# A change to a kernel

A Trainium2 kernel in raw Bass. Each change is traced through the code before it is run; then its result is given, and at the end why.

## The inputs

From the reference program:

~~~python
D_MODEL = 1024
BATCH = 1
SEQ = 1024
DEPTH = 2
GRID_W = 64
CTX_LEN = 256
D_MIX = D_MODEL
GROUP_W = D_MIX // 4
A_HEADS = 4
A_DV = GROUP_W // A_HEADS
A_DK = A_DV // 2
B_HEADS = 4
B_DH = GROUP_W // B_HEADS
CONV_W = 3
C_HEADS = 4
C_DV = GROUP_W // C_HEADS
C_DK = C_DV // 2
GLA_RANK = 16
GLA_TAU = 16.0
D_HEADS = 4
D_KV = 2
D_GROUP = D_HEADS // D_KV
D_HD = GROUP_W // D_HEADS
WINDOW = 128
BLOCK = 128
CHUNK = 64
ROPE_THETA = 10000.0
EPS = 1e-6
F32 = jnp.float32
SPLIT_SIZES = (
    A_HEADS * 2 * A_DK, A_HEADS * 2 * A_DK, A_HEADS * A_DV,
    B_HEADS * B_DH, B_HEADS * B_DH, B_HEADS * B_DH, 4 * B_HEADS, B_HEADS * B_DH,
    C_HEADS * C_DK, C_HEADS * C_DK, C_HEADS * C_DV, 2 * GLA_RANK,
    D_HEADS * D_HD, D_KV * D_HD, D_KV * D_HD,
    D_MIX,
)
N_IN = sum(SPLIT_SIZES)
kernel_name = 'hybrid_parallel_heads_diffusion_block'
_drawn_inputs = setup_inputs
def setup_inputs(seed: int = 0) -> dict:
    key = jax.random.key(seed)
    ks = jax.random.split(key, 24)
    nrm = lambda k, shape, s: s * jax.random.normal(k, shape, F32)
    gain = lambda k, shape: 1.0 + 0.1 * jax.random.normal(k, shape, F32)
    f_bias = jnp.linspace(3.0, 6.0, B_HEADS, dtype=F32)
    zb = jnp.zeros((B_HEADS,), F32)
    gate_base = jnp.stack([zb, f_bias, zb, f_bias])
    return {
        'x': nrm(ks[0], (BATCH, SEQ, D_MODEL), 1.0),
        'c': nrm(ks[1], (BATCH, D_MODEL), 1.0),
        'ctx': nrm(ks[2], (BATCH, CTX_LEN, D_MODEL), 1.0),
        'c_ctx': nrm(ks[3], (D_MODEL,), 1.0),
        'w_mod': nrm(ks[4], (DEPTH, D_MODEL, 3 * D_MODEL), 0.5 * D_MODEL ** -0.5),
        'b_mod': nrm(ks[5], (DEPTH, 3 * D_MODEL), 0.02),
        'norm_g': gain(ks[6], (DEPTH, D_MODEL)),
        'w_in': nrm(ks[7], (DEPTH, D_MODEL, N_IN), D_MODEL ** -0.5),
        'w_out': nrm(ks[8], (DEPTH, D_MIX, D_MODEL), D_MIX ** -0.5),
        'a_qn': gain(ks[9], (DEPTH, A_DK)),
        'a_kn': gain(ks[10], (DEPTH, A_DK)),
        'a_lam': nrm(ks[11], (DEPTH, 4, A_DK), 0.1),
        'a_subln': gain(ks[12], (DEPTH, A_DV)),
        'b_conv_w': nrm(ks[13], (DEPTH, CONV_W, 2 * B_HEADS * B_DH), CONV_W ** -0.5),
        'b_conv_b': nrm(ks[14], (DEPTH, 2 * B_HEADS * B_DH), 0.02),
        'b_gate_b': gate_base + nrm(ks[15], (DEPTH, 4, B_HEADS), 0.1),
        'b_outn': gain(ks[16], (DEPTH, B_DH)),
        'c_wg': nrm(ks[17], (DEPTH, 2, GLA_RANK, C_HEADS * C_DK), GLA_RANK ** -0.5),
        'c_bg': nrm(ks[18], (DEPTH, 2, C_HEADS * C_DK), 0.1),
        'c_outn': gain(ks[19], (DEPTH, C_DV)),
        'd_qn': gain(ks[20], (DEPTH, D_HD)),
        'd_kn': gain(ks[21], (DEPTH, D_HD)),
        'd_sink': nrm(ks[22], (DEPTH, D_HEADS), 0.5),
    }
def setup_inputs(seed=0):
    import zlib
    import numpy as np
    out = dict(_drawn_inputs(seed))
    spreads = {}
    factors = {'ctx': 2.869,
     'b_mod': 2.915,
     'a_qn': 8.0,
     'a_kn': 8.0,
     'a_lam': 7.266,
     'a_subln': 6.166,
     'b_conv_b': 8.0,
     'b_outn': 6.611,
     'c_bg': 8.0,
     'c_outn': 4.083,
     'd_qn': 8.0,
     'd_kn': 8.0,
     'd_sink': 8.0}
    for name, (base, spread) in spreads.items():
        noise = np.random.default_rng([zlib.crc32(name.encode()), seed]).standard_normal(out[name].shape)
        drawn = base * np.exp(spread * noise) if base else spread * noise
        out[name] = jnp.asarray(drawn.astype(out[name].dtype))
    for name, factor in factors.items():
        out[name] = (out[name] * factor).astype(out[name].dtype)
    return out
~~~

## The kernel

This version passes the check below. Parts that the changes do not touch are left out, as marked.

~~~python
from contextlib import ExitStack
import numpy as np
import concourse.bass as bass
from concourse import mybir
F32 = mybir.dt.float32
F32R = mybir.dt.float32r
ALU = mybir.AluOpType
ACT = mybir.ActivationFunctionType
AX = mybir.AxisListType
P = 128
DEPTH = 2
D = 1024
KT = D // P
CTX = 256
# ... lines 15 to 17 left out
NC = CTX // P
GRID_W = 64
HEADS = 4
DH = 64
GW = HEADS * DH
# ... lines 23 to 62 left out
        self.sem, self.n = sem, 0
# ... lines 64 to 70 left out
def layer_program(nc, dram):
    ctx = ExitStack()
    with ctx:
        def keep(name, shape, dt=F32):
            return ctx.enter_context(nc.sbuf_tensor(name, shape, dt))
        def stage_tensor(name, shape, dt=F32):
            return nc.sbuf_tensor(f"{name}_{env['layer']}", shape, dt)
        def signal(name):
            s = stage_ctx[-1].enter_context(nc.semaphore(f"{name}_{env['layer']}", num=first_free + len(stage_sems)))
# ... lines 80 to 82 left out
        ps = ctx.enter_context(nc.psum_tensor("ps", [P, 8, BANK], F32))
# ... lines 84 to 94 left out
        first_free = ahead[-1].sem.num + 1
        env = dict(nc=nc, ps=ps, hT=hT, yT=yT, ring=ring, gate_rows=gate_rows, par=par, cst=cst,
                   csil=csil, mod_cols=keep("mod_cols", [P, 2, KT, 2]), loaded=loaded, slab_used=slab_used,
                   signal=signal, sbuf=stage_tensor, dram=dram, const_loaded=setup_sem[0], first_const_loaded=setup_sem[4], ahead=ahead)
        setup(nc, env, setup_sem[0:4])
        for layer in range(DEPTH):
            env["layer"], env["last"] = layer, layer == DEPTH - 1
            for stage in (stage_modulation, stage_norm, stage_mlstm, stage_gla, stage_diff_attention,
                          stage_window_attention, stage_gates, stage_output):
                with ExitStack() as own:
# ... lines 105 to 107 left out
                    if stage is stage_output:
                        nc.all_engine_barrier(sems_to_clear=range(loaded[0].sem.num, slab_used.sem.num + 1))
# ... lines 110 to 120 left out
def C(env, name, rows=P):
    a, b = CST[name]
    return env["cst"][0:rows, a:b]
def W(env, name, rows=P):
# ... lines 125 to 163 left out
        last = pe.matmul(env["ps"][32 * c:32 * c + 2, bank, :], env["csil"][:, k, :], w[:, k, :],
                         start=k < 4, stop=k >= 4, tile_position=(0, 32 * c), skip_group_check=True)
    return last
def stage_modulation(nc, env):
    ps, signal = env["ps"], env["signal"]
    par_loaded, cleared, mm, ev, turn_mm, dv = (
# ... lines 170 to 180 left out
    with own, nc.Block() as block:
# ... lines 182 to 198 left out
        def _(pe):
            pe.wait_ge(cleared.sem, 2)
# ... lines 201 to 234 left out
        def _(dve):
            for b in range(2):
                dve.memset(ps[:, b, :], 0.0).then_inc(cleared.sem, 1)
            dve.wait_ge(squares.sem, NT)
            dve.tensor_scalar(ms, ss, 1.0 / D, EPS, ALU.mult, ALU.add).then_inc(ms_ready.sem, 1)
# ... lines 240 to 260 left out
    ps, signal, hT = env["ps"], env["signal"], env["hT"]
# ... lines 262 to 294 left out
class SplitProduct:
    def __init__(self, nc, env, own, name, groups, bufs=2, act_weights=False):
        self.env, self.groups, self.BUFS, self.act_weights = env, groups, bufs, act_weights
# ... lines 298 to 323 left out
    def low(self, dve, i):
        g, k = self.steps[i]
        s, c0, w, t0, m, _ = self.groups[g]
        at = i % self.BUFS
# ... lines 328 to 344 left out
    def multiply(self, pe, i, banks=8):
        g, k = self.steps[i]
        sums, at = self.groups[g][5], i % self.BUFS
# ... lines 348 to 364 left out
def channel_sums(chunks, blocks):
    t0 = blocks[0][0]
    return [(True, slice(c * P, (c + 1) * P), slice(b[0] - t0, b[0] - t0 + b[1]), P, b[1]) for c in range(chunks) for b in blocks]
def token_sums(cols, tiles):
    return [(False, slice(0, cols), slice(a * P, (a + 1) * P), P, cols) for a in range(tiles)]
# ... lines 370 to 377 stand in the diff
    with outer:
        v1 = outer.enter_context(env["sbuf"]("b_v", [P, NT, HEADS, DH + 1], F32))
        qkT = outer.enter_context(env["sbuf"]("b_qkT", [P, 4, T], F32))
        cols = ring[:, S_CV % RING, KT * SLAB_W[S_CV]:KT * SLAB_W[S_CV] + 4 * LANES].rearrange("p (q r) -> p q r", q=4)
        lane_at = lambda i: yT[0:LANES, 0, i * P:(i + 1) * P]
# ... lines 383 to 385 left out
        decay = outer.enter_context(env["sbuf"]("b_decay", [P, 4, NT], F32))
        conv_in = [yT[:, c, :] for c in (1, 2, 6, 7)]
        ktm = yT[:, 4:6, :].rearrange("p a t -> p (a t)").rearrange("p (t c) -> p t c", t=NT)
# ... lines 389 to 403 left out
        with ExitStack() as own, nc.Block() as block:
# ... lines 405 to 426 left out
            def _(pool):
                pool.memset(v1[:, :, :, DH:DH + 1], 1.0).then_inc(v_ones.sem, 1)
# ... lines 429 to 437 left out
            def _(pe):
# ... lines 439 to 448 left out
                def back_to_lanes():
                    pe.wait_ge(peaks_ready.sem, 1)
                    pe.matmul(ps[0:LANES, 7, P:P + 2 * NT], C(env, "row_lane", ROWS),
                              ends[:, 0:3:2, :], start=True, stop=True, skip_group_check=True).then_inc(back_mm.sem, 1)
# ... lines 453 to 487 left out
            def _(act):
# ... lines 489 to 511 left out
                def exps():
                    act.wait_ge(lanes_ready.sem, 1)
                    act.activation(g_inter, g_cm, ACT.Exp, bias=lane_ends[0:LANES, 1:2]).then_inc(lane_exps.sem, 1)
                    act.activation(g_floor, g_m, ACT.Exp, scale=-1.0).then_inc(lane_exps.sem, 1)
                    act.activation(g_end, g_a, ACT.Exp, bias=lane_ends[0:LANES, 0:1]).then_inc(lane_exps.sem, 1)
                    act.activation(ends[:, 3, :], ends[:, 3, :], ACT.Exp).then_inc(lane_exps.sem, 1)
                def keep_lanes():
# ... lines 519 to 521 left out
                    act.activation(decay[:, :, :], ps[:, 7, 0:4 * NT].rearrange("p (a b) -> p a b", a=4), ACT.Copy).then_inc(lanes_kept.sem, 1)
                def keep_k(n):
                    act.wait_ge(turned.sem, n + 1)
                    act.activation(ktm[:, 2 * n:2 * n + 2, :].rearrange("p t c -> p (t c)"), ps[:, 6 + n % 2, :], ACT.Copy).then_inc(turned_kept.sem, 1)
# ... lines 526 to 563 left out
            def _(dve):
# ... lines 565 to 578 left out
                def gate_sums():
# ... lines 580 to 583 left out
                    for i, (r, at) in enumerate(WAYS):
# ... lines 585 to 587 left out
                        for j, y in enumerate((g_c, g_e)):
                            dve.tensor_scalar(cut_at[r, j, :], tiles[r, :], y[r, at:at + 1], None, ALU.mult).then_inc(ends_cut.sem, 1)
# ... lines 590 to 632 left out
                        convolve(2 if k == 2 else 3)
                    if g == 3 and k in (5, 7):
                        silu_k(2 if k == 5 else 3)
                for c in range(2):
                    convolve(c)
                for c in range(2):
# ... lines 639 to 647 stand in the diff
            row_parts = tile("b_row_parts", [P, T], F32R)
            sel = tile("b_sel", [P, 8, P], F32R)
            neg = tile("b_neg", [P, 2, P], F32R)
            same = tile("b_same", [P, P], F32R)
            wgt = tile("b_wgt", [P, 2, HEADS, P])
            sw = tile("b_sw", [P, HEADS, P])
            vw = tile("b_vw", [P, 2, HEADS, DH + 1])
            state = tile("b_state", [P, 2, 2, DH + 1])
# ... lines 656 to 667 stand in the diff
                return ps[:, 4 + 2 * (u % 2), 2 * (DH + 1):4 * (DH + 1)].rearrange("p (a d) -> p a d", a=2)[:, hp, :]
            def intra_of(u):
# ... lines 670 to 697 stand in the diff
                    divide(u)
                    if u + 2 < NU:
                        scale_v(u + 2)
                pool.wait_ge(divided.sem, 2 * NU)
# ... lines 702 to 708 stand in the diff
                    if u >= 2:
                        pe.wait_ge(w_ready.sem, HEADS * (u - 1))
                    bank = ps[:, u % 2, :]
                    pe.matmul(bank.rearrange("p (h t) -> p h t", h=HEADS), same[:, :],
                              neg[:, way, :].unsqueeze(1).broadcast_to([P, HEADS, P]), start=True, stop=False, skip_group_check=True)
                    for h in range(HEADS):
                        last = pe.matmul(bank[:, h * P:(h + 1) * P], sel[:, way * HEADS + h, :], row_parts[:, span(u)],
                                         start=False, stop=h == HEADS - 1, skip_group_check=True)
                    last.then_inc(d_mm.sem, 1)
                def scores(u):
                    if u >= 1:
                        pe.wait_ge(sw_ready.sem, u)
                    for h in range(HEADS):
                        last = pe.matmul(ps[:, 2 + h % 2, h // 2 * P:(h // 2 + 1) * P], qkT[half(h), 2 + h // 2, span(u)],
                                         qkT[half(h), h // 2, span(u)], start=True, stop=True, tile_position=(64 * (h % 2), 0))
                    last.then_inc(s_mm.sem, 1)
                pe.wait_ge(parts.sem, 2)
# ... lines 726 to 738 stand in the diff
                    pe.wait_ge(vw_ready.sem, u + 1)
                    for h in range(HEADS):
                        last = pe.matmul(fresh_of(u)[half(h), h // 2, :], ktm[:, j, h * DH:(h + 1) * DH],
                                         vw[:, u % 2, h, :], start=True, stop=True)
                    for h in range(HEADS):
                        last = pe.matmul(inter_of(u)[:, h // 2, h % 2, :], qkT[half(h), h // 2, span(u)],
                                         state[half(h), way, h // 2, :], start=True, stop=True, tile_position=(64 * (h % 2), 0))
                    last.then_inc(u_mm.sem, 1)
                    if u + 1 < NU:
                        scores(u + 1)
                    pe.wait_ge(sw_ready.sem, u + 1)
                    for h in range(HEADS):
                        last = pe.matmul(intra_of(u)[:, h, :], sw[:, h, :], v1[:, j, h, :], start=True, stop=True)
# ... lines 752 to 758 stand in the diff
                    for h in range(HEADS):
                        act.activation(wgt[:, u % 2, h, :], ps[:, u % 2, h * P:(h + 1) * P], ACT.Exp, bias=col(j, 0, way)[:, h:h + 1])\
                           .then_inc(w_ready.sem, 1)
            @block.vector
            def _(dve):
                dve.tensor_copy(row_parts[0:64, :], yT[0:64, 3, :]).then_inc(lows.sem, 1)
                dve.tensor_copy(sel[:, :, :], C(env, "sel_row").rearrange("p (a b) -> p a b", a=8)).then_inc(lows.sem, 1)
                dve.memset(state[:, :, :, :], 0.0).then_inc(zeroed.sem, 1)
                dve.wait_ge(lows.sem, 1)
# ... lines 768 to 773 stand in the diff
                    if u >= 1:
                        dve.wait_ge(intra_mm.sem, u)
                    for o in range(2):
                        ins = dve.tensor_tensor(sw[:, o::2, :], ps[:, 2 + o, 0:2 * P].rearrange("p (e t) -> p e t", e=2),
# ... lines 778 to 784 stand in the diff
                                               col(j, 1, way).rearrange("p (e o) -> p e o", e=2).unsqueeze(3)
                                               .broadcast_to([P, 2, 2, DH + 1]), ALU.mult))
                    for hp in range(2):
                        dve.scalar_tensor_tensor(out=state[:, way, hp, :], in0=state[:, way, hp, :],
                                                 scalar=decay[:, way * 2 + hp, j:j + 1], in1=fresh_of(u)[:, hp, :],
                                                 op0=ALU.mult, op1=ALU.add).then_inc(state_ready.sem, 1)
                    dve.wait_ge(dv2.sem, dv2.n)
                    if u >= 2:
                        dve.wait_ge(divided.sem, 2 * (u - 1))
# ... lines 794 to 799 left out
                    dve.reciprocal(d, d).then_inc(rec_ready.sem, 1)
# ... lines 801 to 806 left out
def turn_out(nc, env, src, tile0, name, slabs=None, spread=False):
    ps, signal, yT = env["ps"], env["signal"], env["yT"]
# ... lines 809 to 812 left out
    with ExitStack() as own, nc.Block() as block:
# ... lines 814 to 827 left out
        def _(dve):
            for i, t in enumerate(pairs):
                dve.wait_ge(sq_ready.sem, i + 1)
                dve.tensor_reduce(stat[:, 0, HEADS * t:HEADS * (t + 2)], sq[:, i % 2, :, :], AX.X, ALU.add).then_inc(summed.sem, 1)
            dve.wait_ge(summed.sem, len(pairs))
            dve.tensor_scalar(live[0], live[0], 1.0 / DH, EPS, ALU.mult, ALU.add).then_inc(mean.sem, 1)
            if spread:
                dve.wait_ge(gate_mm.sem, 4)
                for i in range(4):
                    dve.tensor_tensor(env["gate_rows"][:, i // 2, (i % 2) * 512:(i % 2 + 1) * 512], ps[:, 4 + i, :],
                                      W(env, "b_gt")[:, (i % 2) * 512:(i % 2 + 1) * 512], ALU.add).then_inc(gate_ev.sem, 1)
# ... lines 839 to 876 left out
def stage_gla(nc, env):
    ps, signal, yT = (env[n] for n in ("ps", "signal", "yT"))
    outer = ExitStack()
    with outer:
        vC = yT[:, 4:6, :].rearrange("p a t -> p (a t)").rearrange("p (t c) -> p t c", t=NT)
        qT = outer.enter_context(env["sbuf"]("c_qT", [P, T], F32))
        kT = outer.enter_context(env["sbuf"]("c_kT", [P, T], F32))
        k_tok = outer.enter_context(env["sbuf"]("c_k_tok", [P, NT, P], F32))
        hC = yT[:, 0:2, :].rearrange("p a t -> p (a t)").rearrange("p (t h d) -> p t h d", t=NT, h=HEADS)
        lrT = k_tok[0:2 * RANK + 1, :, :].rearrange("p t c -> p (t c)")
        la_hi = outer.enter_context(env["sbuf"]("c_la_hi", [P, NT, 2 * P], F32R))
        la_lo = outer.enter_context(env["sbuf"]("c_la_lo", [P, NT, 2 * P], F32R))
# ... lines 889 to 898 left out
        with ExitStack() as own, nc.Block() as block:
# ... lines 900 to 907 left out
            def _(sp):
                sp.dma_start(sums_in, env["dram"]["sums"][:, :]).then_inc(sums_loaded.sem, 16)
# ... lines 910 to 1024 left out
            def _(dve):
# ... lines 1026 to 1029 left out
                def decays(n):
# ... lines 1031 to 1036 left out
                for i, (g, k) in enumerate(proj.steps):
# ... lines 1038 to 1042 left out
                    if g == 2 and k == 7:
                        minus(2)
                    if g == 3 and k in (0, 1):
                        minus(3 + k)
                    if g == 3 and k in (5, 6, 7):
                        decays(ORDER[k - 5])
# ... lines 1049 to 1058 stand in the diff
            sums = tile("c_sums", [P, 2, 8 * P], F32R)
            kx = tile("c_kx", [P, 2, 6, P])
            qx = yT[:, 6:8, :].rearrange("p a t -> p (a t)")[:, 0:3 * 6 * P].rearrange("p (u n t) -> p u n t", u=3, n=6)
            spare = env["ring"][:, S_AV % RING, KT * SLAB_W[S_AV]:]
            acc = spare[:, 0:2 * HEADS * P].rearrange("p (w h t) -> p w h t", w=2, h=HEADS)
            decays = [tile("c_decays", [P, 8, P]), spare[:, 2 * HEADS * P:2 * HEADS * P + 8 * P].rearrange("p (n t) -> p n t", n=8)]
            state = tile("c_state", [P, 2, GW])
            start = tile("c_start", [P, 4])
            def out_bank(u):
                return ps[:, 6 + u % 2, 0:GW]
# ... lines 1069 to 1075 stand in the diff
                pool.wait_ge(sums_pool.sem, 1)
                pool.wait_ge(sums_act.sem, 1)
                pool.wait_ge(sums_dve.sem, 1)
                pool.memset(acc[:, :, :, :], 0.0).then_inc(zeroed.sem, 1)
                pool.memset(state[:, :, :], 0.0).then_inc(zeroed.sem, 1)
                for u in range(NU):
                    pool.wait_ge(decay_ready.sem, u + 1)
                    if u >= 2:
                        pool.wait_ge(map_mm.sem, u - 1)
# ... lines 1085 to 1103 stand in the diff
                    act.activation(start[:, u % 4:u % 4 + 1], decays[u % 2][:, 7, end:end + 1], ACT.Copy).then_inc(start_kept.sem, 1)
# ... lines 1105 to 1114 stand in the diff
                    at = slice(way * P, (way + 1) * P)
                    by_tok = sums[:, way, 0:P]
                    pe.matmul(ps[:, 4, 0:P], by_tok, la_hi[:, j, at], start=True, stop=False, skip_group_check=True)
                    pe.matmul(ps[:, 4, 0:P], by_tok, la_lo[:, j, at], start=False, stop=False, skip_group_check=True)
                    pe.matmul(ps[:, 4, P:BANK], la_hi[:, j, at], sums[:, way, P:BANK], start=False, stop=False, skip_group_check=True)
                    pe.matmul(ps[:, 5, :], la_hi[:, j, at], sums[:, way, BANK:2 * BANK], start=True, stop=False)
                    pe.matmul(ps[:, 4, P:BANK], la_lo[:, j, at], sums[:, way, P:BANK], start=False, stop=True, skip_group_check=True)
# ... lines 1122 to 1128 stand in the diff
                    if u >= 1:
                        pe.wait_ge(picked.sem, 3 * u)
                    for n, (a, b) in enumerate(((4, 2), (5, 3), (1, 4))):
                        for h in range(HEADS):
                            r = slice(32 * h, 32 * h + 32)
                            pe.matmul(ps[:, h, n * P:(n + 1) * P], k[r, a, :], q[r, b, :], start=True, stop=True,
                                      tile_position=(32 * h, 0))
                    s0, t0 = (0, 64) if way == 0 else (64, 0)
                    for h in range(HEADS):
                        r = slice(32 * h, 32 * h + 32)
                        pe.matmul(ps[s0:s0 + 64, h, t0:t0 + 64], k[r, 2, s0:s0 + 64], q[r, 0, t0:t0 + 64],
                                  start=True, stop=True, tile_position=(32 * h, s0))
                    for blk in (0, 64):
                        s0, t0 = (blk, blk + 32) if way == 0 else (blk + 32, blk)
                        for h in range(HEADS):
                            r = slice(32 * h, 32 * h + 32)
                            last = pe.matmul(ps[s0:s0 + 32, h, t0:t0 + 32], k[r, 3, s0:s0 + 32], q[r, 1, t0:t0 + 32],
# ... lines 1146 to 1155 stand in the diff
                        last = pe.matmul(new_bank(u)[32 * h:32 * h + 32, h * DH:(h + 1) * DH], kx[:, u % 2, 0, 32 * h:32 * h + 32],
# ... lines 1157 to 1163 stand in the diff
                        pe.wait_ge(finished.sem, u - 1)
                    pe.wait_ge(q_scaled.sem, u + 1)
                    pe.matmul(out_bank(u), qx[:, u % 3, 5, :], state[:, way, :], start=True, stop=False, skip_group_check=True)
                    pe.wait_ge(picked.sem, 3 * (u + 1))
                    for h in range(HEADS):
# ... lines 1169 to 1175 stand in the diff
                    fresh(u)
                    if u + 2 < NU:
                        exponents(u + 2)
                    if u >= 1:
                        out(u - 1)
                out(NU - 1)
            @block.vector
# ... lines 1183 to 1191 stand in the diff
                        dve.wait_ge(o_mm.sem, u - 2)
# ... lines 1193 to 1206 stand in the diff
                    dve.wait_ge(dv2.sem, dv2.n)
                    dve.sem_inc(finished.sem, 1)
# ... lines 1209 to 1215 stand in the diff
                        scale_q(u + 1)
                    dve.wait_ge(map_mm.sem, u + 1)
                    for n in range(3):
                        if n:
                            dve.wait_ge(picked.sem, 3 * u + n)
                        mask = pick[:, way, n, :].unsqueeze(1).broadcast_to([P, HEADS, P])
                        dve.copy_predicated(acc[:, way, :, :], mask, ps[:, 0:HEADS, n * P:(n + 1) * P]).then_inc(picked.sem, 1)
# ... lines 1223 to 1225 left out
def project_qk(nc, env, name, s_qk, groups, width, qkT, v_of, last_slab_next, halves=None):
    ps, signal = env["ps"], env["signal"]
# ... lines 1228 to 1239 left out
    with ExitStack() as own, nc.Block() as block:
# ... lines 1241 to 1286 left out
        def _(act):
            def keep_turned(t):
                act.wait_ge(turned.sem, t + 1)
                at = slice(t * P, (t + 1) * P)
# ... lines 1291 to 1360 left out
        def _(dve):
            def reduce(t):
# ... lines 1363 to 1365 left out
                dve.tensor_reduce(of_tile(ms, t), grouped(sq[:, t % 2, :]), AX.X, ALU.add).then_inc(reduced.sem, 1)
            def means(h):
                dve.wait_ge(reduced.sem, HN * (h + 1))
                dve.tensor_scalar(ms, ms, 1.0 / width, EPS, ALU.mult, ALU.add).then_inc(ms_ready.sem, 1)
# ... lines 1370 to 1382 left out
            def rotate(t):
# ... lines 1384 to 1405 left out
                else:
                    dve.tensor_tensor(rot[:, t % SLOTS, :], rot[:, t % SLOTS, :], turn[:, :], ALU.add).then_inc(rotated.sem, 1)
# ... lines 1408 to 1443 left out
    ps, signal = env["ps"], env["signal"]
# ... lines 1445 to 1521 left out
def attend_pair(nc, env, pair, q4, k4, vA, yA, nlam, spare):
    ps, signal = env["ps"], env["signal"]
    name = f"a{pair}"
    (s_mm, mx, exped, inverse, factored, comb, t_mm, t_kept, o_mm, o_kept, back_mm, o_done, dv, lam_a) = (
        signal(f"{name}_{n}") for n in ("scores", "max", "exp", "inverse", "factor", "combined", "turns", "turn_kept", "out_mm", "out_kept",
                                        "back", "out_scaled", "dve", "lam"))
    SLOTS = 6
    units = [(t, h) for t in kept_tiles(env) for h in range(2)]
    NU = len(units)
# ... lines 1531 to 1540 left out
        return sum(len(chunks(units[i][0])) for i in range(u))
    with ExitStack() as own, nc.Block() as block:
# ... lines 1543 to 1552 left out
        def _(pe):
            def scores(u, c):
# ... lines 1555 to 1562 left out
                last.then_inc(s_mm.sem, 1)
# ... lines 1564 to 1594 left out
            def value(i):
# ... lines 1596 to 1607 left out
                last.then_inc(o_mm.sem, 1)
# ... lines 1609 to 1624 left out
        def _(act):
# ... lines 1626 to 1636 left out
            def keep(u, n):
                a, b = chunks(units[u][0])[n]
                act.wait_ge(t_mm.sem, before(u) + n + 1)
                if n == 0 and u >= 4:
                    act.wait_ge(o_mm.sem, u // 2 - 1)
                act.activation(aT[u % 4][:, a:b, :], ps[:, 6 + n % 2, 0:(b - a) * P].rearrange("p (k t) -> p k t", t=P),
                               ACT.Copy).then_inc(t_kept.sem, 1)
            def keep_out(i):
                act.wait_ge(o_mm.sem, i + 1)
# ... lines 1646 to 1654 left out
            if pair == 0:
                act.wait_ge(lam_a.sem, 2)
                act.activation(lam2[:, :], lam2[:, :], ACT.Exp).then_inc(lam_a.sem, 1)
# ... lines 1658 to 1674 left out
        def _(dve):
            def maximum(u, c):
                t, h = units[u]
                dve.wait_ge(s_mm.sem, 2 * u + c + 1)
# ... lines 1679 to 1690 left out
            def combine(u):
# ... lines 1692 to 1695 left out
                dve.scalar_tensor_tensor(out=p(u, 0, n), in0=p(u, 1, n), scalar=st[:, 0, 3:4],
                                         in1=p(u, 0, n), op0=ALU.mult, op1=ALU.add).then_inc(comb.sem, 1)
# ... lines 1698 to 1717 left out
def stage_window_attention(nc, env):
    ps, signal, yT = env["ps"], env["signal"], env["yT"]
    SCALE = DH ** -0.5
    with ExitStack() as outer:
# ... lines 1722 to 1724 left out
        (masks, s_mm, peak, shift, gap_ready, exped, sunk, total, normed, t_mm, t_kept, o_mm, o_kept) = (
            signal(n) for n in ("d_masks", "d_scores", "d_peak", "d_shift", "d_gap", "d_exp", "d_sunk", "d_total", "d_p_normed",
                                "d_turns", "d_turn_kept", "d_out_mm", "d_out_kept"))
        pairs = [(t, g) for t in kept_tiles(env) for g in range(2)]
        NU = len(pairs)
# ... lines 1730 to 1739 left out
        with ExitStack() as own, nc.Block() as block:
# ... lines 1741 to 1760 left out
            def _(pe):
                def scores(u):
# ... lines 1763 to 1770 left out
                    for a, b in pieces:
                        for kv in range(KV):
                            k0 = kt[a][0]
                            last = pe.matmul(ps[:, 2 * kv + a // 4, a % 4 * P:(a % 4 + b - a) * P], qkT[rows(kv), g, t * P:(t + 1) * P],
                                             qkT[rows(kv), 2, k0 * P:(k0 + b - a) * P], start=a % 4 == 0, stop=not masked,
                                             tile_position=(64 * kv, 0), skip_group_check=True)
# ... lines 1777 to 1780 left out
                    last.then_inc(s_mm.sem, 1)
# ... lines 1782 to 1794 left out
                def value(u):
# ... lines 1796 to 1804 left out
                    last.then_inc(o_mm.sem, 1)
# ... lines 1806 to 1815 left out
            def _(act):
                def keep(u):
                    n = width(u) // P
                    if u >= 2:
                        act.wait_ge(o_mm.sem, u - 1)
# ... lines 1821 to 1828 left out
                for u in range(NU):
# ... lines 1830 to 1837 left out
                    act.activation(st[:, 3, :], st[:, 3, :], ACT.Exp).then_inc(sunk.sem, 1)
# ... lines 1839 to 1877 left out
def stage_gates(nc, env):
    ps, signal, yT, hT = (env[n] for n in ("ps", "signal", "yT", "hT"))
# ... lines 1880 to 1882 left out
    BUFS = 3
# ... lines 1884 to 1886 left out
    sums = [(g, c) for g, q in enumerate(groups) for c in range(q[2])]
# ... lines 1888 to 1890 left out
    with ExitStack() as own, nc.Block() as block:
# ... lines 1892 to 1899 left out
        def _(pe):
            for i, (g, k) in enumerate(steps):
                s, y0, m, b = groups[g]
                at = i % BUFS
# ... lines 1904 to 1940 left out
        def _(dve):
# ... lines 1942 to 1952 left out
            for i, (g, k) in enumerate(steps):
                s, y0, m, b = groups[g]
                at = i % BUFS
# ... lines 1956 to 1985 left out
def stage_output(nc, env):
    ps, signal, yT, dram = (env[n] for n in ("ps", "signal", "yT", "dram"))
# ... lines 1988 to 1994 left out
    BUFS = 3
# ... lines 1996 to 2005 left out
    with ExitStack() as own, nc.Block() as block:
# ... lines 2007 to 2022 left out
        def _(pe):
            for i, (g, k) in enumerate(steps):
                at = i % BUFS
# ... lines 2026 to 2040 left out
        def _(dve):
# ... lines 2042 to 2053 left out
            for i, (g, k) in enumerate(steps):
                n, half = groups[g]
                at = i % BUFS
# ... lines 2057 to 2076 left out
        def _(act):
# ... lines 2078 to 2081 left out
            for i, (g, k) in enumerate(steps):
                half = groups[g][1]
# ... lines 2084 to 2116 left out
    for way in range(2):
# ... lines 2118 to 2130 left out
    for way in range(2):
# ... lines 2132 to 2140 left out
        for half in halves:
# ... lines 2142 to 2151 left out
    for way in range(2):
        for lev, half in enumerate((64, 32, 16, 8, 4)):
# ... lines 2154 to 2199 left out
        for way in range(2):
# ... lines 2201 to 2230 left out
~~~

## The check

Each version is built for the chip and then run in the instruction-level simulator with its race detector on. The run must end, and the outputs must be finite and agree with the reference within bounds. A version can fail by a data race, a semaphore race, a deadlock, NaN or inf, wrong values, a read of memory that it has not written, or a refusal by the build. The simulator fills memory that was never written with NaN and refuses most reads of bytes that still belong to an earlier tile.

## Change 1, to the kernel above

~~~diff
--- before.py
+++ after.py
@@ -370,8 +370,11 @@
 def scan_order(way):
     return list(range(NT)) if way == 0 else list(range(NC - 1, -1, -1)) + list(range(NT - 1, NC - 1, -1))
 UNITS = [(way, i, scan_order(way)[i]) for i in range(NT) for way in range(2)]
-def second_visit(u):
-    return any(UNITS[n][2] == UNITS[u][2] for n in range(u))
+STATE_ONLY = UNITS[0:2 * NC]
+def output_units(env):
+    return UNITS[2 * NC:] if env["last"] else UNITS
+def second_visit(units, u):
+    return any(units[n][2] == units[u][2] for n in range(u))
 def stage_mlstm(nc, env):
     ps, signal, yT, ring = (env[n] for n in ("ps", "signal", "yT", "ring"))
     outer = ExitStack()
@@ -639,9 +642,9 @@
                     dve.wait_ge(act_s.sem, 3 + c)
                     dve.tensor_tensor(qkT[:, c, :], qkT[:, c, :], conv_in[c], ALU.mult).then_inc(silu_ready.sem, 1)
                 dve.wait_ge(silu_ready.sem, 4)
-        (parts, lows, d_mm, s_mm, w_ready, sw_ready, u_mm, intra_mm, vw_ready, num_ready, rec_ready, divided, dv2, state_ready, zeroed) = (
+        (parts, lows, d_mm, s_mm, w_ready, sw_ready, u_mm, intra_mm, vw_ready, num_ready, rec_ready, divided, dv2, state_ready, zeroed, ctx_vw, ctx_mm, ctx_state) = (
             signal(n) for n in ("b_parts", "b_lows", "b_logs_mm", "b_scores_mm", "b_weight", "b_weighted", "b_new_mm",
-                                "b_intra_mm", "b_vw", "b_num", "b_rec", "b_divided", "b_dve2", "b_state", "b_zeroed"))
+                                "b_intra_mm", "b_vw", "b_num", "b_rec", "b_divided", "b_dve2", "b_state", "b_zeroed", "b_ctx_vw", "b_ctx_mm", "b_ctx_state"))
         with ExitStack() as own, nc.Block() as block:
             def tile(name, shape, dt=F32):
                 return own.enter_context(env["sbuf"](name, shape, dt))
@@ -656,12 +659,14 @@
             tmp = tile("b_tmp", [P, HEADS, DH + 1])
             num = tile("b_num", [P, 2, HEADS, DH + 1])
             den = tile("b_den", [P, 2, HEADS])
-            NU = len(UNITS)
+            units = output_units(env)
+            alone = STATE_ONLY if env["last"] else []
+            NU = len(units)
             WARM = 20
             def col(j, q, way):
                 return cols[:, q, 64 * way + HEADS * j:64 * way + HEADS * (j + 1)]
             def span(u):
-                return slice(UNITS[u][2] * P, (UNITS[u][2] + 1) * P)
+                return slice(units[u][2] * P, (units[u][2] + 1) * P)
             def half(h):
                 return slice(64 * (h % 2), 64 * (h % 2) + 64)
             def fresh_of(u, hp=slice(0, 2)):
@@ -670,28 +675,37 @@
                 return ps[:, 5 + 2 * (u % 2), 2 * (DH + 1):6 * (DH + 1)].rearrange("p (h d) -> p h d", h=HEADS)
             def inter_of(u):
                 return ps[:, 4 + 2 * (u % 2):6 + 2 * (u % 2), 0:2 * (DH + 1)].rearrange("p o (e d) -> p e o d", e=2)
+            def ctx_place(u):
+                return vw[:, u, :, :] if u < 2 else num[:, u - 2, :, :]
+            def ctx_bank(u):
+                return ps[:, 4 + u, 2 * (DH + 1):4 * (DH + 1)].rearrange("p (a d) -> p a d", a=2)
             @block.gpsimd
             def _(pool):
+                for u, (way, i, j) in enumerate(alone):
+                    pool.tensor_tensor(ctx_place(u), v1[:, j, :, :], col(j, 3, way).unsqueeze(2).broadcast_to([P, HEADS, DH + 1]), ALU.mult)\
+                        .then_inc(ctx_vw.sem, 1)
                 pool.tensor_copy(neg[:, :, :], C(env, "neg").rearrange("p (a b) -> p a b", a=2)).then_inc(parts.sem, 1)
                 pool.tensor_copy(same[:, :], C(env, "ident")).then_inc(parts.sem, 1)
                 def scale_v(u):
-                    way, i, j = UNITS[u]
+                    way, i, j = units[u]
                     if u >= 2:
                         pool.wait_ge(u_mm.sem, u - 1)
                     pool.tensor_tensor(vw[:, u % 2, :, :], v1[:, j, :, :],
                                        col(j, 3, way).unsqueeze(2).broadcast_to([P, HEADS, DH + 1]), ALU.mult)\
                         .then_inc(vw_ready.sem, 1)
                 def divide(u):
-                    way, i, j = UNITS[u]
+                    way, i, j = units[u]
                     rec = den[:, u % 2, :].unsqueeze(2).broadcast_to([P, HEADS, DH])
                     n = num[:, u % 2, :, 0:DH]
                     pool.wait_ge(rec_ready.sem, u + 1)
-                    if second_visit(u):
+                    if second_visit(units, u):
                         pool.tensor_tensor(n, n, rec, ALU.mult).then_inc(divided.sem, 1)
                         pool.wait_ge(divided.sem, 2 * u + 1)
                         pool.tensor_tensor(hB[:, j, :, :], hB[:, j, :, :], n, ALU.add).then_inc(divided.sem, 1)
                     else:
                         pool.tensor_tensor(hB[:, j, :, :], n, rec, ALU.mult).then_inc(divided.sem, 2)
+                if alone:
+                    pool.wait_ge(ctx_mm.sem, len(alone))
                 scale_v(0)
                 scale_v(1)
                 for u in range(NU):
@@ -702,7 +716,7 @@
             @block.tensor
             def _(pe):
                 def logs(u):
-                    way, i, j = UNITS[u]
+                    way, i, j = units[u]
                     if u == 0:
                         pe.wait_ge(parts.sem, 2)
                         pe.wait_ge(lows.sem, 3)
@@ -726,13 +740,21 @@
                 for i in range(WARM):
                     pe.matmul(ps[:, 1, :].rearrange("p (h t) -> p h t", h=HEADS), same[:, :],
                               neg[:, 0, :].unsqueeze(1).broadcast_to([P, HEADS, P]), start=True, stop=True)
+                for u, (way, i, j) in enumerate(alone):
+                    pe.wait_ge(ctx_vw.sem, u + 1)
+                    for h in range(HEADS):
+                        last = pe.matmul(ctx_bank(u)[half(h), h // 2, :], ktm[:, j, h * DH:(h + 1) * DH], ctx_place(u)[:, h, :],
+                                         start=True, stop=True)
+                    last.then_inc(ctx_mm.sem, 1)
                 logs(0)
                 scores(0)
-                for u, (way, i, j) in enumerate(UNITS):
+                for u, (way, i, j) in enumerate(units):
                     if u + 1 < NU:
                         logs(u + 1)
                     if u == 0:
                         pe.wait_ge(zeroed.sem, 1)
+                        if alone:
+                            pe.wait_ge(ctx_state.sem, 2 * len(alone))
                     if u >= 2:
                         pe.wait_ge(state_ready.sem, 2 * (u - 1))
                         pe.wait_ge(num_ready.sem, u - 1)
@@ -752,7 +774,7 @@
                     last.then_inc(intra_mm.sem, 1)
             @block.scalar
             def _(act):
-                for u, (way, i, j) in enumerate(UNITS):
+                for u, (way, i, j) in enumerate(units):
                     act.wait_ge(d_mm.sem, u + 1)
                     if u >= 2:
                         act.wait_ge(sw_ready.sem, u - 1)
@@ -768,6 +790,16 @@
                 dve.tensor_tensor(row_parts[64:P, :], yT[0:64, 3, :], row_parts[0:64, :].bitcast(F32), ALU.subtract)\
                    .then_inc(lows.sem, 1)
                 dve.wait_ge(zeroed.sem, 1)
+                for u, (way, i, j) in enumerate(alone):
+                    dve.wait_ge(ctx_mm.sem, u + 1)
+                    if u >= 2:
+                        dve.wait_ge(ctx_state.sem, 2 * (u - 1))
+                    for hp in range(2):
+                        dve.scalar_tensor_tensor(out=state[:, way, hp, :], in0=state[:, way, hp, :],
+                                                 scalar=decay[:, way * 2 + hp, j:j + 1], in1=ctx_bank(u)[:, hp, :],
+                                                 op0=ALU.mult, op1=ALU.add).then_inc(ctx_state.sem, 1)
+                if alone:
+                    dve.wait_ge(ctx_state.sem, 2 * len(alone))
                 def weigh(u):
                     dve.wait_ge(w_ready.sem, HEADS * (u + 1))
                     dve.wait_ge(s_mm.sem, u + 1)
@@ -778,7 +810,7 @@
                                                 wgt[:, u % 2, o::2, :], ALU.mult)
                     ins.then_inc(sw_ready.sem, 1)
                 def finish(u):
-                    way, i, j = UNITS[u]
+                    way, i, j = units[u]
                     dve.wait_ge(u_mm.sem, u + 1)
                     dve.wait_ge(intra_mm.sem, u + 1)
                     dv2.mark(dve.tensor_tensor(tmp[:, :, :].rearrange("p (e o) d -> p e o d", e=2), inter_of(u),
@@ -1049,10 +1081,12 @@
                 decays(ORDER[3])
                 decays(ORDER[4])
                 dve.wait_ge(dv.sem, dv.n)
-        (sums_pool, sums_act, sums_dve, expo_mm, decay_ready, k_scaled, q_scaled, map_mm, picked, o_mm, u_mm, finished, zeroed, cleared, dv2, start_kept) = (
+        (sums_pool, sums_act, sums_dve, expo_mm, decay_ready, k_scaled, q_scaled, map_mm, picked, o_mm, u_mm, finished, zeroed, cleared, dv2, start_kept, ctx_expo, ctx_decay, ctx_k, ctx_mm, ctx_state) = (
             signal(n) for n in ("c_sums_pool", "c_sums_act", "c_sums_dve", "c_expo_mm", "c_decay", "c_k_scaled", "c_q_scaled", "c_map_mm",
-                                "c_picked", "c_out_mm", "c_new_mm", "c_finished", "c_zeroed", "c_cleared", "c_dve2", "c_start_kept"))
-        NU = len(UNITS)
+                                "c_picked", "c_out_mm", "c_new_mm", "c_finished", "c_zeroed", "c_cleared", "c_dve2", "c_start_kept", "c_ctx_expo", "c_ctx_decay", "c_ctx_k", "c_ctx_mm", "c_ctx_state"))
+        units = output_units(env)
+        alone = STATE_ONLY if env["last"] else []
+        NU = len(units)
         with ExitStack() as own, nc.Block() as block:
             def tile(name, shape, dt=F32):
                 return own.enter_context(env["sbuf"](name, shape, dt))
@@ -1069,7 +1103,9 @@
             def new_bank(u):
                 return ps[:, 6 + u % 2, GW:2 * GW]
             def span(u):
-                return slice(UNITS[u][2] * P, (UNITS[u][2] + 1) * P)
+                return slice(units[u][2] * P, (units[u][2] + 1) * P)
+            def ctx_new(u):
+                return ps[:, 6 + u % 2, (u // 2) * GW:(u // 2 + 1) * GW]
             @block.gpsimd
             def _(pool):
                 pool.tensor_copy(sums[:, 0, 0:BANK], sums_in[:, 0:BANK]).then_inc(sums_pool.sem, 1)
@@ -1085,19 +1121,25 @@
                         pool.wait_ge(u_mm.sem, u - 1)
                     pool.tensor_tensor(kx[:, u % 2, 1:6, :], decays[u % 2][:, 1:6, :],
                                        kT[:, span(u)].unsqueeze(1).broadcast_to([P, 5, P]), ALU.mult).then_inc(k_scaled.sem, 1)
-                    pool.tensor_tensor(kx[:, u % 2, 0, :], decays[u % 2][:, 0, :], k_tok[:, UNITS[u][2], :], ALU.mult)\
+                    pool.tensor_tensor(kx[:, u % 2, 0, :], decays[u % 2][:, 0, :], k_tok[:, units[u][2], :], ALU.mult)\
                         .then_inc(k_scaled.sem, 1)
             @block.scalar
             def _(act):
                 act.activation(sums[:, 0, BANK:], sums_in[:, BANK:2 * BANK], ACT.Copy).then_inc(sums_act.sem, 1)
+                if alone:
+                    act.wait_ge(ctx_expo.sem, 1)
+                    act.activation(decays[1][:, :, :], ps[:, 4:6, :].rearrange("p b (n t) -> p (b n) t", n=4), ACT.Exp)\
+                       .then_inc(ctx_decay.sem, 1)
                 for u in range(NU):
+                    if u == 1 and alone:
+                        act.wait_ge(ctx_state.sem, len(alone))
                     act.wait_ge(expo_mm.sem, u + 1)
                     if u >= 2:
                         act.wait_ge(k_scaled.sem, 2 * (u - 1))
                         act.wait_ge(q_scaled.sem, u - 1)
                     act.activation(decays[u % 2][:, :, :], ps[:, 4:6, :].rearrange("p b (n t) -> p (b n) t", n=4), ACT.Exp)\
                        .then_inc(decay_ready.sem, 1)
-                    end = P - 1 if UNITS[u][0] == 0 else 0
+                    end = P - 1 if units[u][0] == 0 else 0
                     act.wait_ge(decay_ready.sem, u + 1)
                     if u >= 4:
                         act.wait_ge(finished.sem, u - 3)
@@ -1105,10 +1147,12 @@
             @block.tensor
             def _(pe):
                 def exponents(u):
-                    way, i, j = UNITS[u]
+                    way, i, j = units[u]
                     if u == 0:
                         pe.wait_ge(sums_pool.sem, 1)
                         pe.wait_ge(sums_act.sem, 1)
+                        if alone:
+                            pe.wait_ge(ctx_decay.sem, 1)
                     else:
                         pe.wait_ge(sums_dve.sem, 1)
                         pe.wait_ge(decay_ready.sem, u)
@@ -1122,7 +1166,7 @@
                     pe.matmul(ps[:, 5, :], la_lo[:, j, at], sums[:, way, BANK:2 * BANK], start=False, stop=True)\
                       .then_inc(expo_mm.sem, 1)
                 def levels(u):
-                    way, i, j = UNITS[u]
+                    way, i, j = units[u]
                     q, k = qx[:, u % 3, :, :], kx[:, u % 2, :, :]
                     pe.wait_ge(k_scaled.sem, 2 * u + 1)
                     pe.wait_ge(q_scaled.sem, u + 1)
@@ -1146,10 +1190,12 @@
                                              start=True, stop=True, tile_position=(32 * h, s0))
                     last.then_inc(map_mm.sem, 1)
                 def fresh(u):
-                    way, i, j = UNITS[u]
+                    way, i, j = units[u]
                     pe.wait_ge(k_scaled.sem, 2 * u + 2)
                     if u == 0:
                         pe.wait_ge(cleared.sem, 2)
+                        if alone:
+                            pe.wait_ge(ctx_state.sem, len(alone))
                     if u >= 2:
                         pe.wait_ge(finished.sem, u - 1)
                     for h in range(HEADS):
@@ -1157,7 +1203,7 @@
                                          vC[:, j, h * DH:(h + 1) * DH], start=True, stop=True, tile_position=(0, 32 * h))
                     last.then_inc(u_mm.sem, 1)
                 def out(u):
-                    way, i, j = UNITS[u]
+                    way, i, j = units[u]
                     if u == 0:
                         pe.wait_ge(zeroed.sem, 2)
                     if u >= 2:
@@ -1169,7 +1215,32 @@
                         last = pe.matmul(out_bank(u)[:, h * DH:(h + 1) * DH], acc[:, way, h, :], vC[:, j, h * DH:(h + 1) * DH],
                                          start=False, stop=h == HEADS - 1, skip_group_check=True)
                     last.then_inc(o_mm.sem, 1)
+                def ctx_exponents():
+                    pe.wait_ge(sums_pool.sem, 1)
+                    pe.wait_ge(sums_act.sem, 1)
+                    pe.wait_ge(sums_dve.sem, 1)
+                    for u, (way, i, j) in enumerate(alone):
+                        at, b, n = slice(way * P, (way + 1) * P), 4 + u // 2, 2 * (u % 2) * P
+                        by_tok, whole = sums[:, way, 0:P], sums[:, way, 7 * P:8 * P]
+                        pe.matmul(ps[:, b, n:n + P], by_tok, la_hi[:, j, at], start=u % 2 == 0, stop=False, skip_group_check=True)
+                        pe.matmul(ps[:, b, n:n + P], by_tok, la_lo[:, j, at], start=False, stop=False, skip_group_check=True)
+                        pe.matmul(ps[:, b, n + P:n + 2 * P], la_hi[:, j, at], whole, start=False, stop=False, skip_group_check=True)
+                        last = pe.matmul(ps[:, b, n + P:n + 2 * P], la_lo[:, j, at], whole, start=False, stop=u % 2 == 1,
+                                         skip_group_check=True)
+                    last.then_inc(ctx_expo.sem, 1)
+                def ctx_fresh():
+                    pe.wait_ge(cleared.sem, 2)
+                    for u, (way, i, j) in enumerate(alone):
+                        pe.wait_ge(ctx_k.sem, u + 1)
+                        for h in range(HEADS):
+                            last = pe.matmul(ctx_new(u)[32 * h:32 * h + 32, h * DH:(h + 1) * DH], kx[:, 1, u, 32 * h:32 * h + 32],
+                                             vC[:, j, h * DH:(h + 1) * DH], start=True, stop=True, tile_position=(0, 32 * h))
+                        last.then_inc(ctx_mm.sem, 1)
+                if alone:
+                    ctx_exponents()
                 exponents(0)
+                if alone:
+                    ctx_fresh()
                 exponents(1)
                 for u in range(NU):
                     levels(u)
@@ -1183,9 +1254,23 @@
             def _(dve):
                 dve.tensor_copy(sums[:, 1, :], sums_in[:, 2 * BANK:]).then_inc(sums_dve.sem, 1)
                 for u in range(2):
-                    dve.memset(new_bank(u), 0.0).then_inc(cleared.sem, 1)
+                    dve.memset(ps[:, 6 + u, :] if alone else new_bank(u), 0.0).then_inc(cleared.sem, 1)
+                for u, (way, i, j) in enumerate(alone):
+                    dve.wait_ge(ctx_decay.sem, 1)
+                    dve.tensor_tensor(kx[:, 1, u, :], decays[1][:, 2 * u, :], k_tok[:, j, :], ALU.mult).then_inc(ctx_k.sem, 1)
+                if alone:
+                    dve.wait_ge(zeroed.sem, 2)
+                for u, (way, i, j) in enumerate(alone):
+                    end = P - 1 if way == 0 else 0
+                    dve.wait_ge(ctx_mm.sem, u + 1)
+                    if u >= 2:
+                        dve.wait_ge(ctx_state.sem, u - 1)
+                    dve.scalar_tensor_tensor(out=state[:, way, :], in0=state[:, way, :], scalar=decays[1][:, 2 * u + 1, end:end + 1],
+                                             in1=ctx_new(u), op0=ALU.mult, op1=ALU.add).then_inc(ctx_state.sem, 1)
+                if alone:
+                    dve.wait_ge(ctx_state.sem, len(alone))
                 def scale_q(u):
-                    way, i, j = UNITS[u]
+                    way, i, j = units[u]
                     dve.wait_ge(decay_ready.sem, u + 1)
                     if u >= 3:
                         dve.wait_ge(map_mm.sem, u - 2)
@@ -1193,14 +1278,14 @@
                     dve.tensor_tensor(qx[:, u % 3, :, :], decays[u % 2][:, 2:8, :], qT[:, span(u)].unsqueeze(1).broadcast_to([P, 6, P]), ALU.mult)\
                        .then_inc(q_scaled.sem, 1)
                 def finish(u):
-                    way, i, j = UNITS[u]
+                    way, i, j = units[u]
                     dve.wait_ge(start_kept.sem, u + 1)
                     dve.wait_ge(u_mm.sem, u + 1)
                     dve.wait_ge(o_mm.sem, u + 1)
                     dv2.mark(dve.scalar_tensor_tensor(out=state[:, way, :], in0=state[:, way, :], scalar=start[:, u % 4:u % 4 + 1],
                                                       in1=new_bank(u), op0=ALU.mult, op1=ALU.add))
                     o = out_bank(u).rearrange("p (h d) -> p h d", h=HEADS)
-                    if second_visit(u):
+                    if second_visit(units, u):
                         dv2.mark(dve.tensor_tensor(hC[:, j, :, :], o, hC[:, j, :, :], ALU.add))
                     else:
                         dv2.mark(dve.tensor_copy(hC[:, j, :, :], o))
@@ -1209,7 +1294,7 @@
                 pick = C(env, "pick").bitcast(mybir.dt.uint32).rearrange("p (a b c) -> p a b c", a=2, b=3)
                 scale_q(0)
                 dve.wait_ge(zeroed.sem, 1)
-                for u, (way, i, j) in enumerate(UNITS):
+                for u, (way, i, j) in enumerate(units):
                     if u >= 2:
                         finish(u - 2)
                     if u + 1 < NU:
~~~

### Trace

1. Hunks in order.
- Helpers: `STATE_ONLY = UNITS[0:2 * NC]`, `output_units`, and `second_visit` with a list argument.
- mLSTM: three semaphores `ctx_vw`, `ctx_mm`, `ctx_state`; `units`, `alone`, `NU`; `ctx_place` (slots of `vw`, then of `num`); `ctx_bank` (banks 4 to 7, columns 130:260).
- mLSTM Pool, PE and DVE: a prologue each, over `alone`, plus waits before `scale_v(0)` and before unit 0.
- GLA: five semaphores; `ctx_new` (banks 6 and 7, two 256-column halves).
- GLA ACT: one Exp into `decays[1]`; a wait at u == 1.
- GLA PE: `ctx_exponents` (banks 4, 5), `ctx_fresh` (banks 6, 7), waits in `exponents(0)` and `fresh(0)`.
- GLA DVE: memset of whole banks 6 and 7, writes to `kx[:, 1, u, :]`, four updates of `state`.

2. Unit lists. T is CTX plus SEQ, 1280 tokens, so NT = 10 and NC = 2. `scan_order(1)` is 1, 0, 9 down to 2. `UNITS[0:4]` is (0,0,0), (1,0,1), (0,1,1), (1,1,0). `units` in the last layer keeps j from 2 to 9 for both ways, 16 units. Each j still occurs twice, and `second_visit(units, u)` looks only inside the shortened list, so the first visit writes `hB` or `hC` and the second adds. Context tiles of `hB` are left unwritten in layer 1. The lines that pick tiles for `turn_out` are left out; nothing printed reads those tiles into an output.

3. mLSTM buffers. Pool writes `vw[:,0]`, `vw[:,1]`, `num[:,0]`, `num[:,1]`, all [P, 4, 65], from `v1` and `cols` of the previous block. PE waits `ctx_vw` at 1, 2, 3, 4. Could `scale_v(0)` overwrite `vw[:,0]` during a read? Pool waits `ctx_mm` >= 4 first. Could `finish(0)` overwrite `num`? DVE waits `ctx_state` >= 8, and each of those updates followed `ctx_mm`. Both close. Pool operands are in SBUF, which is legal.

4. mLSTM banks. Unit u uses bank 4+u, so DVE reading bank 4 meets PE writing bank 5: distinct. WARM used bank 1. `logs` and `scores` use 0 to 3. The first main write into bank 4 comes after `pe.wait_ge(ctx_state.sem, 2 * len(alone))`, 8. Every access here is ordered per bank.

5. mLSTM state. For u = 2 DVE waits `ctx_state` >= 2, which covers both halves of unit 0 (same way); u = 3 waits 4, covering unit 1. The final wait of 8 covers `finish`. `state` was zeroed and `zeroed` waited for. `parts` precedes the PE loop and depends on nothing new except Pool's four unwaited multiplies, so no cycle arises.

6. GLA exponents. u = 0 writes bank 4 columns 0:256, u = 1 bank 4 256:512, u = 2 and 3 the same in bank 5. `start` is true only for even u, on the first matmul in each bank. The Trainium skill's PSUM page states that such a matmul clears bits over the whole bank in the quadrants written and that later flag-free matmuls overwrite where bits are clear; the hi products overwrite and the lo products add. Column block 7P:8P of `sums` is the source of index 7 in the main layout, so `whole` matches the `decays[..][:, 7, end]` use. After Exp, index 2u is the token decay and 2u+1 the whole decay, as DVE reads them.

7. `decays[1]` lies in `spare`, now written before main unit 0. Could `sums_in` share those bytes? Its definition is left out. ACT waits `ctx_expo`, and PE raised that only after `sums_pool`, `sums_act` and `sums_dve`, so all readers of `sums_in` are done. Banks 4 and 5 are reused by `exponents(0)` after `ctx_decay` >= 1. ACT overwrites `decays[1]` at u = 1 after `ctx_state` >= 4, when DVE's reads are finished.

8. `kx[:, 1, 0:4, :]`. DVE writes, `ctx_k` counts 1 to 4, PE waits u+1. Pool's main write to slot 1 needs `decay_ready` >= 2, which ACT gives only after `ctx_state` >= 4, hence after `ctx_mm` = 4. Closed.

9. Deadlock walk in GLA: PE `ctx_exponents`, ACT Exp, DVE four `ctx_k`, PE `exponents(0)`, `ctx_fresh`, DVE updates, ACT u = 1, PE `exponents(1)` (needs `decay_ready` 1, raised at u = 0). Pool's `zeroed` needs only the sums copies. The run advances.

10. Banks of `ctx_fresh`. `ctx_new(u)` is `ps[:, 6 + u % 2, (u // 2) * GW:...]`:
- u = 0: bank 6, 0:256.
- u = 1: bank 7, 0:256.
- u = 2: bank 6, 256:512.
- u = 3: bank 7, 256:512.

PE waits only `pe.wait_ge(ctx_k.sem, u + 1)` inside the loop. DVE issues all four `ctx_k` multiplies before its first state update, so `ctx_k` holds nothing back in PE relative to those updates. DVE's update 0 waits `ctx_mm` >= 1 and reads bank 6, columns 0:256, on all 128 partitions. PE, having raised `ctx_mm` to 1, goes through the four matmuls of u = 1 and then writes bank 6 for u = 2.

11. Does anything order DVE's read of bank 6 against PE's u = 2 write? `ctx_state` is waited for by PE only in `fresh(0)`, after all four. `cleared` is satisfied already. Nothing does. The same holds for DVE update 1 (bank 7, after `ctx_mm` 2) against PE u = 3. The columns differ, yet the Trainium skill's PSUM page says a TensorE write and a VectorE read in one bank and quadrant collide even on disjoint columns. PE's tiles 32h and DVE's 128 partitions share every quadrant.

12. Main-loop comparison: `finish(u)` waits both `u_mm` and `o_mm` before reading bank 6 + u % 2, and `fresh(u)` waits `finished` >= u-1, so PE and DVE never hold one bank together there. The new loop lacks such a wait.

13. Values: off-diagonal blocks stay zero from the whole-bank memset, u = 2 and 3 updates wait `ctx_state` 1 and 2, and unit 0 of `fresh` waits 4. Arithmetic agrees with the old recurrence.

14. Weighing: step 11 is the sole fault, present in layer 1 on every schedule as a missing order, with the overlap likely since u = 2 follows one short group. The remaining doubt is whether disjoint columns of one bank count in the detector. A PSUM bank conflict is the expected first failure.

Verdict before the run: it fails with a data race (chance of passing: 10 in 100).

### Result

The version failed with a data race.

~~~text
PsumBankConflict: PSUM bank conflict (core 0): DVE READ(ps) and the earlier PE WRITE(ps) both use PSUM bank 6, partitions 0-31, and nothing orders them: the earlier instruction is PE instruction #7457 and engine DVE is only synchronized with PE instructions through #7452.
Prior Instruction I-18379 :  PE Matmult wait:S[c_ctx_k_1]>=3 out=[dt.float32@ps_set+3328:[[4096, 32], [1, 64]]] in=[dt.float32@yT_set+5376:[[10240, 128], [1, 64]], dt.float32@c_kx_1_set+1024:[[1536, 128], [1, 32]]] start_tensor_calc=True stop_tensor_calc=True tile_size=(128, 32) tile_position=(0, 0) 
Current Instruction I-19177 : DVE TensorScalarPtr wait:S[c_ctx_mm_1]>=1 out=[dt.float32@c_state_1_set:[[512, 128], [1, 256]]] in=[dt.float32@c_state_1_set:[[512, 128], [1, 256]], dt.float32@ring_set+7423:[[8192, 128], [1, 1]], dt.float32@ps_set+3072:[[4096, 128], [1, 256]]] op0=AluOpType.mult reverse0=False op1=AluOpType.add reverse1=False apply_transpose=False is_tensor_scalar_addr=False is_scalar_tensor_tensor=True is_tensor_tensor_scan=False negate_second_output=False  update:S[c_ctx_state_1]++1
~~~

## Trying a fix

Step 11 found it: DVE reads bank 6 once `c_ctx_mm_1` reaches 1, while PE writes offset 3328 after only `c_ctx_k_1` >= 3. `ctx_fresh` must wait on `ctx_state` before reusing a bank; bank 7 needs it too.

~~~diff
--- before.py
+++ after.py
@@ -1233,4 +1233,6 @@
                     for u, (way, i, j) in enumerate(alone):
                         pe.wait_ge(ctx_k.sem, u + 1)
+                        if u >= 2:
+                            pe.wait_ge(ctx_state.sem, u - 1)
                         for h in range(HEADS):
                             last = pe.matmul(ctx_new(u)[32 * h:32 * h + 32, h * DH:(h + 1) * DH], kx[:, 1, u, 32 * h:32 * h + 32],
~~~

Units 2 and 3 now wait for DVE updates 0 and 1, the last readers of banks 6 and 7. Those updates need only `ctx_mm` 1 and 2 and `zeroed`, all raised without units 2 or 3, so no cycle forms. No buffer or semaphore is added. The remaining risk is a later fault hidden by this one, most likely in left-out lines that might read the context tiles now unwritten in the last layer. Chance of passing: 88 in 100.

The patched version passed the check.

The run confirms that ordering units 2 and 3 behind updates 0 and 1 satisfies the check (the patched version was not run on a chip). The patch cures the fault with just that order. It gives up the overlap of unit 2 with update 0 and of unit 3 with updates 0 and 1; unit 2 may still run beside update 1, which reads the other bank. The bank 7 half was not tested alone.

## Why change 1 failed

The deciding rule is in the message and in the Trainium skill's PSUM page: two engines may not touch one bank and quadrant together, disjoint columns included. Before the change, the waits on `u_mm`, `o_mm` and `finished` that step 12 names kept PE's writes and DVE's reads apart in banks 6 and 7.

A chip would meet the fault too where the accesses overlap: that page reports error 1004 and mostly wrong data for the reader (not run).

The trace in hindsight. The verdict before the run was right. One slip did not bear on it: step 9 lists ACT's u = 1 before PE's `exponents(1)`, but ACT's Exp there waits for `expo_mm` 2, which `exponents(1)` raises; `exponents(1)` needs `decay_ready` 1 from u = 0, so no cycle follows. Steps 10 and 11 decided it. The open doubt of step 14, whether disjoint columns of one bank count in the detector, is settled: they do. Step 11's second pair, update 1 against unit 3 in bank 7, is not named by the message; in the patched version unit 3 waits for `ctx_state` 2, which orders it. Step 2 rested on left-out lines for the choice of tiles in `turn_out`, and step 7 for where `sums_in` lies.

To carry over. When a change packs results of several units into different columns of one PSUM bank, check that no other engine touches an early unit while PE may write a later one in the same bank and quadrant; the reader's wait for the early unit's completion count does not order that.
